# A change to a kernel

A Trainium2 kernel in raw Bass. Each change is traced through the code before it is run; then its result is given, and at the end why.

## The inputs

From the reference program:

~~~python
D_MODEL = 1024
BATCH = 1
SEQ = 512
DEPTH = 2
HEAD_DIM = 64
SB_HEADS = 8
SB_WIDTH = SB_HEADS * HEAD_DIM
SB_BLOCK = 128
LRU_WIDTH = 512
LRU_BLOCKS = 8
LRU_BLOCK_DIM = LRU_WIDTH // LRU_BLOCKS
LRU_C = 8.0
CONV_WIDTH = 4
AB_IN_WIDTH = 3 * SB_WIDTH + 2 * LRU_WIDTH
AB_MIX_WIDTH = SB_WIDTH + LRU_WIDTH
SWA_HEADS = 16
SWA_KV_HEADS = 4
SWA_GROUP = SWA_HEADS // SWA_KV_HEADS
SWA_WINDOW = 128
C_IN_WIDTH = (SWA_HEADS + 2 * SWA_KV_HEADS) * HEAD_DIM
C_MIX_WIDTH = SWA_HEADS * HEAD_DIM
ROPE_THETA = 10000.0
N_EXPERTS = 16
N_GROUPS = 4
GROUP_SIZE = N_EXPERTS // N_GROUPS
TOP_K = 2
D_FF = 512
PLE_DIM = 256
N_EVEN = (DEPTH + 1) // 2
N_ODD = DEPTH // 2
DEEPNORM_ALPHA = (2 * DEPTH) ** 0.25
DEEPNORM_BETA = (8 * DEPTH) ** -0.25
LN_EPS = 1e-5
kernel_name = "hybrid_sb_lru_swa_grouped_moe_deepnorm"
~~~

The reference program's inputs, by name, type and shape:

~~~text
x: float32 [1, 512, 1024]
p: float32 [2, 1, 512, 256]
positions: int32 [1, 512]
w_in_ab: float32 [1, 1024, 2560]
w_out_ab: float32 [1, 1024, 1024]
conv_w: float32 [1, 4, 512]
conv_b: float32 [1, 512]
lru_w_r: float32 [1, 8, 64, 64]
lru_b_r: float32 [1, 512]
lru_w_i: float32 [1, 8, 64, 64]
lru_b_i: float32 [1, 512]
lru_lambda: float32 [1, 512]
w_qkv_c: float32 [1, 1024, 1536]
w_out_c: float32 [1, 1024, 1024]
sinks_c: float32 [1, 16]
ln_mix_g: float32 [2, 1024]
ln_mix_b: float32 [2, 1024]
ln_ffn_g: float32 [2, 1024]
ln_ffn_b: float32 [2, 1024]
w_router: float32 [1024, 16]
b_router: float32 [16]
exp_w_gate: float32 [2, 16, 1024, 512]
exp_w_up: float32 [2, 16, 1024, 512]
exp_w_down: float32 [2, 16, 512, 1024]
ple_w_proj: float32 [2, 256, 1024]
ple_w_gate: float32 [2, 1024, 1024]
ple_b_gate: float32 [2, 1024]
~~~

## The kernel

This version passes the check below. Parts that the changes do not touch are left out, as marked.

~~~python
import concourse.bass as bass
from concourse import mybir
from contextlib import ExitStack
F32 = mybir.dt.float32
BF16 = mybir.dt.bfloat16
I32 = mybir.dt.int32
ALU = mybir.AluOpType
ACT = mybir.ActivationFunctionType
AX = mybir.AxisListType
P = 128
D = 1024
S = 512
DEPTH = 2
NT = S // P
DC = D // P
# ... lines 16 to 22 left out
NE, NG, GS = 16, 4, 4
# ... lines 24 to 29 left out
SLOTS = 6
SLOT_W = DC * 512
WINDOWS = S // P
L_IN = 0
L_OUT = (5, 61)
L_MOE = (7, 63)
L_PLE = (55, 111)
# ... lines 37 to 44 left out
def trunk(nc, x, p, positions, w_in_ab, w_out_ab, conv_w, conv_b, lru_w_r, lru_b_r, lru_w_i,
# ... lines 46 to 48 left out
    with ExitStack() as ctx:
        def sb(name, shape, dt=F32):
            return ctx.enter_context(nc.sbuf_tensor(name, shape, dt))
        def sem(name):
            return ctx.enter_context(nc.semaphore(name))
        ring = sb("ring", [P, SLOTS * SLOT_W])
        x_tok = sb("x_tok", [P, NT, D])
        xT = sb("xT", [P, DC, S])
        vec_mix = sb("vec_mix", [P, 2, D])
        w_bd = sb("w_bd", [P, 2, LC, P])
        work = sb("work", [P, 15360])
# ... lines 60 to 65 left out
        w_rt = sb("w_rt", [P, DC, NE])
# ... lines 67 to 86 left out
        bank = [ctx.enter_context(nc.psum_tensor(f"bank{i}", [P, 512], F32)) for i in range(8)]
        x_dram = [nc.dram_tensor(f"x_rows{i}", [S, D], F32).ap() for i in range(DEPTH)]
        y_dram = [[nc.dram_tensor(f"y_rows{i}_{w}", [NE * P, D], F32).ap() for w in range(WINDOWS)] for i in range(DEPTH)]
        def wk(at, n):
            return work[:, at:at + n]
        def slot(n):
            s = n % SLOTS
            return ring[:, s * SLOT_W:(s + 1) * SLOT_W]
        qT = wk(0, 2048).rearrange("p (c s) -> p c s", c=4)
        kT = wk(2048, 2048).rearrange("p (c s) -> p c s", c=4)
        v0 = wk(4096, 2048).rearrange("p (t n) -> p t n", t=NT)
        gr = wk(6144, 2048).rearrange("p (c s) -> p c s", c=LC)
        xr = wk(8192, 2048).rearrange("p (c s) -> p c s", c=LC)
        xc = wk(10240, 2048).rearrange("p (c s) -> p c s", c=LC)
        gi = wk(12288, 2048).rearrange("p (c s) -> p c s", c=LC)
        r_t = wk(14336, 512)
        r_d = wk(14848, 512)
        rows = work[0:36, 0:P]
        pos_row = work[32:36, P:2 * P].bitcast(I32)
        slot_i = wk(14336, P).bitcast(I32)
        turns_i = wk(14848, P).bitcast(I32).rearrange("p (t f) -> p t f", t=NT)
        zb = [wk(8192 + SEGW * i, SEGW) for i in range(3)]
        xT_flat = xT[:, :, :].rearrange("p c s -> p (c s)")
        tb = [wk(12032, SEGW), xT_flat[:, 2048:2048 + SEGW]]
        y_sb = wk(13312, 2048).rearrange("p (t n) -> p t n", t=NT)
        raw = [wk(1280 * i, 1280) for i in range(2)]
        rope_a, rope_b = wk(2560, 1280), wk(3840, 1280)
        rot = [wk(5120 + 1536 * i, 1536) for i in range(2)]
        qT1 = wk(8192, 4096).rearrange("p (c s) -> p c s", c=8)
        kT1 = wk(12288, 2048).rearrange("p (c s) -> p c s", c=4)
        v1 = wk(14336, 1024).rearrange("p (t n) -> p t n", t=NT)
        sc = [wk(1024 * i, 1024).rearrange("p (h s) -> p h s", h=GRP) for i in range(2)]
        pT1 = [wk(2048 + 1024 * i, 1024).rearrange("p (j n) -> p j n", j=2) for i in range(2)]
        y_sw = [wk(4096 + 1024 * i, 1024) for i in range(2)]
        vec_ffn = wk(0, 2048).rearrange("p (k n) -> p k n", k=2)
        b_ple = wk(2048, 1024)
        p_tok = wk(3072, 1024).rearrange("p (t n) -> p t n", t=NT)
        pT = wk(4096, 1024).rearrange("p (c s) -> p c s", c=2)
        xe = [wk(5120 + 1024 * i, 1024) for i in range(2)]
        xeT = [wk(7168 + 1024 * i, 1024).rearrange("p (c s) -> p c s", c=DC) for i in range(2)]
        hh = [wk(9216 + 512 * i, 512) for i in range(2)]
        hT = [wk(10240 + 512 * i, 512) for i in range(2)]
        th = [wk(11264 + 512 * i, 512) for i in range(2)]
        yy = [wk(12288 + 1024 * i, 1024) for i in range(2)]
# ... lines 131 to 140 stand in the diff
        s_vffn = sem("ln_ffn_loaded")
        s_p = sem("p_loaded")
        s_posn = sem("positions_loaded")
        s_posf = sem("positions_cast")
        ring_full = [sem(f"ring_full{i}") for i in range(SLOTS)]
# ... lines 146 to 151 left out
        tr_out = sem("transposed_copied")
# ... lines 153 to 183 left out
        lg_full = sem("logits_summed")
        s_lg = sem("logits_shifted")
        s_ex = sem("router_exp_ready")
# ... lines 187 to 189 left out
        id_full = sem("table_summed")
        s_idx = sem("table_ready")
# ... lines 192 to 207 left out
        s_yg = [sem(f"y_rows_gathered{i}") for i in range(2)]
        s_y1 = sem("y1_scaled")
        s_comb = sem("combined")
        pg_full = sem("ple_gate_summed")
        s_pg = sem("ple_gate_biased")
        s_pt = sem("ple_tanh_ready")
        s_pp = sem("ple_proj_read")
# ... lines 215 to 232 left out
        ov = {(i, w): [sem(f"ov_{n}_{i}_{w}") for n in ("enter", "loaded", "step", "written", "dve", "y_gathered", "x_gathered")]
              for i in range(DEPTH) for w in range(1, WINDOWS)}
        block = ctx.enter_context(nc.Block())
        def wait(eng, s, v):
            if not (isinstance(v, int) and v <= 0):
                eng.wait_ge(s, v)
        def overflow(eng, i, body, stored=()):
            eng.wait_ge(s_most, i + 1)
            most = eng.value_load(most_i[0:1, 0:1], min_val=0, max_val=S)
            for w in range(1, WINDOWS):
                with eng.If(most > w * P):
                    enter = ov[i, w][0]
                    for s in stored:
                        eng.wait_ge(s, 16 * (NE // 2) * (i + 1))
                    eng.drain().then_inc(enter, 1)
                    eng.wait_ge(enter, 5)
                    body(i, w)
            return most
        OV_ROUTE = 3
        OV = 10
        OV_NAMES = ("xeT", "xeT_out", "gu", "tanh", "silu", "h", "hT", "hT_out", "y", "y_out")
# ... lines 254 to 260 stand in the diff
                        return op_full, 8 * i + 7 + n - L_OUT[i]
                    if L_MOE[i] <= n < L_MOE[i] + 3 * NE:
                        e, k = divmod(n - L_MOE[i], 3)
                        return (g_full, u_full, ye_full)[k], (NE * i + e + 1) * (2 if k == 2 else 1)
                    if L_PLE[i] <= n < L_PLE[i] + 3:
                        return pg_full, 8 * i + min(7 + n - L_PLE[i], 8)
                if L_QKV <= n < L_QKV + 3:
                    return qkv_full, 3 * (NT - 1) + n - L_QKV + 1
                return proj_full, 4 * (n - L_IN + 1)
            def load(n, src, j=0, e_dst=None):
                if n >= SLOTS:
                    s, v = last_use(n - SLOTS)
                    if not isinstance(j, int):
                        v = (4 if s is ye_full else 2) * j + v
                    sp.wait_ge(s, v)
                dst = slot(n)[:, 0:e_dst] if e_dst else slot(n)
                sp.dma_start(dst.rearrange("p (c n) -> p c n", c=src.shape[1]), src)\
                  .then_inc(ring_full[n % SLOTS], 16)
            def cols(w, a):
                return w[:, a:a + 512].rearrange("(p c) n -> p c n", c=DC)
            def out_cols(w, a):
                return w[:, a:a + 512].rearrange("(c p) n -> p c n", c=DC)
            def experts(i):
                def expert_src(e):
                    sel = (lambda w: w[i, e]) if isinstance(e, int) else \
                          (lambda w: w[i, bass.ds(e, 1)].rearrange("o k n -> (o k) n"))
                    return (sel(exp_w_gate).rearrange("(p c) n -> p c n", c=DC),
                            sel(exp_w_up).rearrange("(p c) n -> p c n", c=DC),
                            sel(exp_w_down).rearrange("(p c) n -> p c n", c=FC))
                return expert_src
            def moe(i):
                src = experts(i)
                for e in range(2):
                    for k, s in enumerate(src(e)):
                        load(L_MOE[i] + 3 * e + k, s)
                with sp.Fori(0, NE // 2 - 1) as j:
                    for b in range(2, 4):
                        for k, s in enumerate(src(2 * j + b)):
# ... lines 299 to 325 stand in the diff
            n_tr = [0]
            def weights(n, j=0):
                pe.wait_ge(ring_full[n % SLOTS], 16 * (n // SLOTS + 1 + j) if isinstance(j, int) else 16 * j + 16 * (n // SLOTS + 1))
                return slot(n).rearrange("p (c n) -> p c n", n=512)
            def turn4(src):
                n = n_tr[0]
                wait(pe, tr_out, n - 1)
                for k in range(4):
                    last = tr(bank[n % 2][:, k * P:(k + 1) * P], src(k), ident[:, :])
                last.then_inc(tr_full, 1)
                n_tr[0] += 1
            def turn_x(t):
                for a in range(2):
                    turn4(lambda k: x_tok[:, t, 4 * a + k::DC])
# ... lines 340 to 356 stand in the diff
                    if kind < 4:
                        last = mm(o[:, :], w[:, c, j * P:(j + 1) * P], xT[:, c, :], start=c == 0, stop=c == DC - 1)
                    else:
                        last = mm(o[:, :], xT[:, c, j * P:(j + 1) * P], w[:, c, :], start=c == 0, stop=c == DC - 1)
                last.then_inc(proj_full, 1)
                if n in (8, 10, 12, 14):
# ... lines 363 to 367 left out
                    for k in range(2):
                        wait(pe, gate_out, 2 * c - 1 + k)
                        mm(bank[6 + k][:, :], w_bd[:, k, c, :], xc[:, c, :], start=True, stop=True).then_inc(gate_full, 1)
            def z_scores(h):
                r, c = HD * (h % 2), h // 2
                wait(pe, z_out, h)
                for kt in (0, 1, 3, 2):
                    o = SEG[kt]
                    b, o = bank[2 + o // 512], o % 512
                    last = mm(b[:, o:o + S - kt * P], kT[r:r + HD, c, kt * P:(kt + 1) * P], qT[r:r + HD, c, kt * P:S],
                              start=True, stop=True)
                last.then_inc(z_full, 1)
            def after_sums(h):
                pe.wait_ge(s_spm, h + 1)
                wait(pe, s_arg, h)
                t = tb[h % 2]
                for kt in (0, 1, 3, 2):
                    b, o = bank[5 + SEG[kt] // 512], SEG[kt] % 512
                    for k2 in range(kt, NT):
                        width = S - k2 * P
                        last = mm(b[:, o + (k2 - kt) * P:o + (k2 - kt) * P + width],
# ... lines 389 to 391 left out
            def weigh(h):
                pe.wait_ge(s_wm, h + 1)
                wait(pe, y_out, h - 1)
                for qt in range(NT):
                    for kt in range(qt + 1):
                        o = SEG[kt] + (qt - kt) * P
                        last = mm(bank[h % 2][:, qt * HD:(qt + 1) * HD], zb[h % 3][:, o:o + P],
# ... lines 399 to 412 left out
            def out_proj(i, t):
                for n in range(2):
                    K = 8 * i + 2 * t + n
                    w = weights(L_OUT[i] + n)
                    wait(pe, op_out, K - 3)
                    for c in range(DC):
                        src = gr[:, c - 4, :] if i == 0 and c >= 4 else xT[:, c, :]
                        last = mm(bank[2 + K % 4][:, :], src[:, t * P:(t + 1) * P], w[:, c, :], start=c == 0, stop=c == DC - 1)
                    last.then_inc(op_full, 1)
# ... lines 422 to 432 stand in the diff
                for e in range(NE):
                    for t in range(NT):
                        last = mm(bank[4][:, 2 * e:2 * e + 2], onehot[t][:, e, :], tok_id[:, t, :], start=t == 0, stop=t == NT - 1)
                last.then_inc(done, 1)
            def router(i):
# ... lines 438 to 449 stand in the diff
                        mm(bank[3][:, t * NE:(t + 1) * NE], (stri_bf if t2 == t else ones_bf)[:, :], mask_bf[:, t2, :],
                           start=t2 == 0, stop=t2 == t)
                for t in range(NT):
                    last = mm(bank[3][:, NT * NE:(NT + 1) * NE], ones_bf[:, :], mask_bf[:, t, :], start=t == 0, stop=t == NT - 1)
                last.then_inc(rk_full, 1)
                table_sums(id_full, s_onehot, i + 1)
            def experts(i):
                N0 = NE * i
                L = L_MOE[i]
                def turn_xe(half, par, E):
                    b = bank[1 - half]
                    for k in range(4):
                        last = tr(b[:, k * P:(k + 1) * P], xe[par][:, 4 * half + k::DC], ident[:, :])
                    last.then_inc((xa_full, xb_full)[half], 1)
                def gate_up(par, E, n, j):
                    pe.wait_ge(xa_out, E + 1)
                    pe.wait_ge(xb_out, E + 1)
                    wait(pe, s_h, E - 1)
                    for k in range(2):
                        w = weights(n + k, j)
                        for c in range(DC):
                            last = mm(bank[2 + 2 * par + k][:, :], xeT[par][:, c, :], w[:, c, :], start=c == 0, stop=c == DC - 1)
# ... lines 472 to 477 left out
                def down(par, E, n, j, half):
                    if half == 0:
                        pe.wait_ge(ht_out, E + 1)
                        weights(n, j)
                    w = slot(n).rearrange("p (c n) -> p c n", n=D)
                    wait(pe, ye_out, 2 * E - 1 + half)
                    for c in range(FC):
                        last = mm(bank[6 + half][:, :], hT[par][:, c * P:(c + 1) * P], w[:, c, half * 512:(half + 1) * 512],
# ... lines 486 to 511 left out
                    step(0, 2 * j + (N0 + 2), L + 6, j, False, False, 16 * j + (G0 + 32))
                step(1, N0 + NE - 1, L + 3 * (NE - 1), 0, False, True, 0)
                turn_hidden(1, N0 + NE - 1)
                down(1, N0 + NE - 1, L + 3 * NE - 1, 0, 0)
# ... lines 516 to 521 stand in the diff
                        pe.wait_ge(step, OV * e + (at[name] - 1))
                    before("xeT")
                    pe.wait_ge(loaded, 48 * e + 48)
                    pe.wait_ge(ov[i, w][6], 16 * e + 16)
                    for c in range(DC):
                        last = tr(bank[c // 4][:, (c % 4) * P:(c % 4 + 1) * P], xe[0][:, c::DC], ident[:, :])
                    last.then_inc(step, 1)
# ... lines 529 to 535 stand in the diff
                        last = tr(bank[0][:, c * P:(c + 1) * P], hh[0][:, c::FC], ident[:, :])
                    last.then_inc(step, 1)
# ... lines 538 to 565 stand in the diff
            def qkv():
                xT_ready()
                for t in range(NT + 1):
                    if t < NT:
                        for n in range(3):
                            K = 3 * t + n
                            w = weights(L_QKV + n)
                            wait(pe, qkv_out, K - 5)
                            for c in range(DC):
                                last = mm(bank[2 + K % 6][:, :], xT[:, c, t * P:(t + 1) * P], w[:, c, :], start=c == 0, stop=c == DC - 1)
# ... lines 576 to 580 left out
            def scores(u):
                b, kv = divmod(u, SWA_KV)
                wait(pe, sc_out, u - 1)
                lo = (b - 1) * P if b else 0
                for g in range(GRP):
# ... lines 586 to 588 left out
                    last = mm(o, qT1[r:r + HD, h // 2, b * P:(b + 1) * P], kT1[r:r + HD, kv, lo:(b + 1) * P], start=True, stop=True)
                last.then_inc(sc_full, 1)
            def swa():
                xT_ready()
                scores(0)
                for u in range(SWA_KV * NT):
# ... lines 595 to 599 left out
                    pe.wait_ge(tr_out, n_tr[0])
                    wait(pe, pt_cur, u)
                    wait(pe, pt_prev, u - SWA_KV)
# ... lines 603 to 609 left out
                    wait(pe, pv_out, u - 1)
                    for g in range(GRP):
                        for j in js:
                            last = mm(bank[6 + u % 2][:, g * HD:(g + 1) * HD], pT1[u % 2][:, j, g * P:(g + 1) * P],
# ... lines 614 to 619 left out
            for i in range(DEPTH):
# ... lines 621 to 623 left out
                xT_ready()
# ... lines 625 to 629 left out
                overflow(pe, i, window)
                ple_and_turn(i)
        @block.scalar
        def _(act):
            A = nc.scalar.activation
            n_tr, n_seq = [0], [0]
            def link(inst):
                inst.then_inc(s_act, 1)
                n_seq[0] += 1
                act.wait_ge(s_act, n_seq[0])
            def copy_out(dst, view="p (c s) -> p c s", **kw):
                n = n_tr[0]
                act.wait_ge(tr_full, n + 1)
                A(dst, bank[n % 2][:, :].rearrange(view, **kw), ACT.Copy).then_inc(tr_out, 1)
                n_tr[0] += 1
            def copy_x(t):
                for a in range(2):
                    copy_out(xT[:, 4 * a:4 * a + 4, t * P:(t + 1) * P], c=4)
            act.dma_start(pos_row, positions[0].rearrange("(t p) -> t p", p=P)).then_inc(s_posn, 16)
            for k, v in enumerate((conv_b, lru_b_r, lru_b_i, lru_lambda)):
                act.dma_start(rows[LC * k:LC * k + LC, :], v[0].rearrange("(c p) -> c p", p=P)).then_inc(s_small, 16)
            act.dma_start(rows[16:32, :], conv_w[0].rearrange("w (c p) -> (w c) p", p=P)).then_inc(s_small, 16)
# ... lines 652 to 654 left out
            for k, w in enumerate((lru_w_r, lru_w_i)):
# ... lines 656 to 658 left out
            act.dma_start(w_rt[:, :, :], w_router.rearrange("(p c) e -> p c e", c=DC)).then_inc(s_bd, 16)
# ... lines 660 to 662 left out
            A(lru_p[:, 0:4, :], bank[0][:, 0:16].rearrange("p (k c) -> p k c", k=4), ACT.Copy)
            A(conv_p[:, :, :], bank[0][:, 16:32].rearrange("p (w c) -> p w c", w=4), ACT.Copy)
            A(route[:, 0:4], bank[0][:, 32:36], ACT.Copy).then_inc(tr_out, 1)
            n_tr[0] += 1
            for t in range(NT):
                copy_x(t)
            act.wait_ge(s_lrup, 1)
            A(lru_p[:, 5, :], lru_p[:, 5, :], ACT.Exp).then_inc(s_lrup, 1)
            act.wait_ge(s_ang, 2)
            A(cos_t[:, :, :], cos_t[:, :, :], ACT.Sin).then_inc(s_rope, 1)
            A(sin_t[:, 1, :, :], sin_t[:, 1, :, :], ACT.Sin).then_inc(s_rope, 1)
            for n in range(20):
                kind, j = n // 4, n % 4
                act.wait_ge(proj_full, n + 1)
                dst = ((xr, gr, qT, kT, v0)[kind])[:, j, :]
                A(dst, bank[2 + n % 4][:, :], ACT.Gelu_apprx_tanh if kind == 1 else ACT.Copy).then_inc(proj_out, 1)
                if n in (9, 11, 13, 15):
# ... lines 680 to 683 left out
                    wait(act, s_u2, c)
                    A(r_t, bank[6][:, :], ACT.Tanh, scale=0.5, bias=lru_p[:, 1, c:c + 1]).then_inc(gate_out, 1)
                    act.wait_ge(gate_full, 2 * c + 2)
                    A(gi[:, c, :], bank[7][:, :], ACT.Tanh, scale=0.5, bias=lru_p[:, 2, c:c + 1]).then_inc(gate_out, 1)
                    act.wait_ge(gate_out, 2 * c + 1)
                    A(r_t, r_t, ACT.Tanh, scale=lru_p[:, 4, c:c + 1], bias=lru_p[:, 4, c:c + 1]).then_inc(s_T, 1)
            act.wait_ge(s_u2, LC)
            A(gi[:, :, :], gi[:, :, :], ACT.Sqrt, scale=-1.0).then_inc(s_sq, 1)
            def z_copy(h):
                act.wait_ge(z_full, h + 1)
                wait(act, y_full, h - 2)
                for b, (o, n) in enumerate(((0, 512), (512, 512), (1024, 256))):
                    last = A(zb[h % 3][:, o:o + n], bank[2 + b][:, 0:n], ACT.Copy, scale=HD ** -0.5)
                last.then_inc(z_out, 1)
            def log1p_exp(h):
                act.wait_ge(s_neg, h + 1)
                link(A(tb[h % 2], tb[h % 2], ACT.Exp))
                A(tb[h % 2], tb[h % 2], ACT.Ln, bias=1.0).then_inc(s_ln1p, 1)
# ... lines 702 to 704 left out
            for h in range(SBH):
# ... lines 706 to 709 left out
                A(zb[h % 3], zb[h % 3], ACT.Exp).then_inc(s_w, 1)
            for t in range(NT):
                copy_out(xT[:, 0:4, t * P:(t + 1) * P], c=4)
            def normalize(i, kind, t):
                act.wait_ge(s_nb, 4 * (2 * i + kind) + t + 1)
                A(x_tok[:, t, :], x_tok[:, t, :], ACT.Identity, scale=lnp[:, t, 1:2], bias=lnp[:, t, 2:3]).then_inc(s_xn, 1)
            def norm_and_copy(i):
                for t in range(NT + 1):
                    if t < NT:
                        normalize(i, 0, t)
                    if t >= 1:
                        act.wait_ge(s_xln, 8 * i + t)
                        act.dma_start(x_dram[i][(t - 1) * P:t * P, :], x_tok[:, t - 1, :]).then_inc(s_xd, 16)
                        copy_x(t - 1)
            def moe_loads(i):
# ... lines 725 to 727 left out
                act.dma_start(vec_ffn[:, 1, :], ln_ffn_b[i].partition_broadcast(P)).then_inc(s_vffn, 16)
                act.dma_start(b_ple, ple_b_gate[i].partition_broadcast(P)).then_inc(s_vffn, 16)
                if i + 1 < DEPTH:
                    act.wait_ge(s_xln, 8 * i + 4)
# ... lines 732 to 742 stand in the diff
                    act.wait_ge(g_full, E + 1)
                    wait(act, s_h, E - 1)
                    A(th[par], bank[2 + 2 * par][:, :], ACT.Tanh, scale=0.5).then_inc(s_th, 1)
                def xe_copy(half, par, E):
                    act.wait_ge((xa_full, xb_full)[half], E + 1)
                    A(xeT[par][:, 4 * half:4 * half + 4, :], bank[1 - half][:, :].rearrange("p (c s) -> p c s", c=4), ACT.Copy)\
                        .then_inc((xa_out, xb_out)[half], 1)
                def y_copy(half, par, E, wr):
                    act.wait_ge(ye_full, 2 * E + 1 + half)
                    if half == 0:
                        wait(act, y_wr[par], wr)
                    A(yy[par][:, half * 512:(half + 1) * 512], bank[6 + half][:, :], ACT.Copy).then_inc(ye_out, 1)
# ... lines 755 to 782 left out
            def window(i, w):
                step, written = ov[i, w][2:4]
                def expert(e, peeled):
# ... lines 786 to 788 left out
                    for k in range(2):
                        last = A(xeT[0][:, 4 * k:4 * k + 4, :], bank[k][:, :].rearrange("p (c s) -> p c s", c=4), ACT.Copy)
                    last.then_inc(step, 1)
                    before("tanh")
                    A(th[0], bank[2][:, :], ACT.Tanh, scale=0.5).then_inc(step, 1)
# ... lines 794 to 796 left out
                    for k in range(2):
                        last = A(yy[0][:, k * 512:(k + 1) * 512], bank[6 + k][:, :], ACT.Copy)
# ... lines 799 to 806 left out
            def ple(i):
                def tanh(k):
                    act.wait_ge(s_pg, 8 * i + k + 1)
                    A(gt[k % 2], gt[k % 2], ACT.Tanh, scale=0.5).then_inc(s_pt, 1)
                def after(t):
                    if i + 1 < DEPTH:
                        copy_x(t)
                    else:
                        act.wait_ge(s_px, 8 * i + 2 * t + 2)
                        act.dma_start(out[0, t * P:(t + 1) * P, :], x_tok[:, t, :]).then_inc(s_out, 16)
                def scale_and_norm(t):
                    act.wait_ge(s_yg[t % 2], 32 * (2 * i + t // 2 + 1))
                    A(yg[t % 2][:, 0, :], yg[t % 2][:, 0, :], ACT.Copy, scale=wgt[:, 0, t:t + 1]).then_inc(s_y1, 1)
# ... lines 820 to 832 stand in the diff
                    if t < NT:
                        wait(act, s_rot, t - 1)
                        for n in range(3):
                            K = 3 * t + n
                            act.wait_ge(qkv_full, K + 1)
                            b = bank[2 + K % 6]
                            if n < 2:
                                A(raw[t % 2][:, n * 512:(n + 1) * 512], b[:, :], ACT.Copy).then_inc(qkv_out, 1)
                            else:
                                A(raw[t % 2][:, 1024:1280], b[:, 0:256], ACT.Copy)
                                A(v1[:, t, :], b[:, 256:512], ACT.Copy).then_inc(qkv_out, 1)
# ... lines 844 to 848 left out
            def swa():
                def probs(u):
# ... lines 851 to 854 left out
                    for g in range(GRP):
                        A(sc[u % 2][:, g, lo:], sc[u % 2][:, g, lo:], ACT.Exp, bias=m[:, 4 + g:5 + g], accum_out=m[:, 8 + g:9 + g])
                    A(m[:, 12:16], m[:, 12:16], ACT.Exp).then_inc(s_pr, 1)
                probs(0)
                for u in range(SWA_KV * NT):
                    act.wait_ge(pt_full, u + 1)
                    A(pT1[u % 2][:, 1, :], bank[1][:, :], ACT.Copy).then_inc(pt_cur, 1)
                    if u + 1 < SWA_KV * NT:
                        probs(u + 1)
                    if u % SWA_KV == SWA_KV - 1:
                        b = u // SWA_KV
                        for a in range(2):
                            copy_out(xT[:, 4 * a:4 * a + 4, b * P:(b + 1) * P], c=4)
            for i in range(DEPTH):
# ... lines 869 to 875 left out
                overflow(act, i, window, y_wr)
# ... lines 877 to 879 left out
        def _(dve):
            V = nc.vector
            n_seq = [0]
            def link(inst):
                inst.then_inc(s_dve, 1)
                n_seq[0] += 1
                dve.wait_ge(s_dve, n_seq[0])
            dve.wait_ge(s_posn, 16)
            V.tensor_copy(rows[32:36, :], pos_row).then_inc(s_posf, 1)
            dve.wait_ge(tr_out, 1)
# ... lines 890 to 947 left out
            def softplus(h):
                z, t = zb[h % 3], tb[h % 2]
                dve.wait_ge(z_out, h + 1)
                wait(dve, c_full, h - 1)
# ... lines 952 to 954 left out
            def argument(h):
                dve.wait_ge(c_full, h + 1)
                for b, (o, n) in enumerate(((0, 512), (512, 512), (1024, 256))):
# ... lines 958 to 973 left out
            def ln_stats(i, kind, t):
                for k in range(2):
                    last = V.bn_stats(st[:, t, k, :], x_tok[:, t, k * 512:(k + 1) * 512])
# ... lines 977 to 979 left out
            def ln_bias(i, kind, t):
                dve.wait_ge(s_rstd, 4 * (2 * i + kind) + t + 1)
                V.scalar_tensor_tensor(lnp[:, t, 2:3], mv[:, t, 0:1], -1.0, lnp[:, t, 1:2], ALU.mult, ALU.mult).then_inc(s_nb, 1)
            def ln_scale(i, kind, t, g):
                dve.wait_ge(s_xn, 4 * (2 * i + kind) + t + 1)
                V.tensor_tensor(x_tok[:, t, :], x_tok[:, t, :], g, ALU.mult).then_inc(s_xg, 1)
            def add_and_norm(i):
                dve.wait_ge(s_vmix, 32 * (i + 1))
                for t in range(NT):
                    for n in range(2):
                        K = 8 * i + 2 * t + n
                        dve.wait_ge(op_full, K + 1)
                        xs = x_tok[:, t, n * 512:(n + 1) * 512]
                        last = V.scalar_tensor_tensor(xs, xs, ALPHA, bank[2 + K % 4][:, :], ALU.mult, ALU.add).then_inc(op_out, 1)
# ... lines 994 to 1003 left out
            def table(link=link):
                sums = bank[4][:, 0:2 * NE].rearrange("p (e k) -> p e k", k=2)
                link(V.tensor_copy(route[:, 192:224], bank[4][:, 0:2 * NE]))
# ... lines 1007 to 1018 stand in the diff
                v3 = lambda a: a.rearrange("p (g x) -> p g x", x=GS)
                t3 = lambda a: a.rearrange("p (t e) -> p t e", t=NT)
                g1, g2, mk, gsum, geq, ohg, m1, m2 = (tmp(16) for _ in range(8))
                gm, p1, p2, den = (tmp(4) for _ in range(4))
# ... lines 1023 to 1025 left out
                def first_max(src3, mx, oh3, t3_, c3, mk_, n, key_):
                    link(V.tensor_reduce(mx, src3, AX.X, ALU.max))
                    link(V.tensor_tensor(t3_, src3, over(mx, n), ALU.is_equal))
                    link(V.tensor_tensor(c3, t3_, key_, ALU.mult))
# ... lines 1030 to 1036 stand in the diff
                dve.wait_ge(s_ex, i + 1)
                link(V.tensor_reduce(den, te, AX.X, ALU.add))
                link(V.reciprocal(den, den))
                link(V.tensor_tensor(te, te, over(den, NE), ALU.mult))
                first_max(gx, g1, v3(oh1), v3(t1), v3(c1), mk, GS, key)
                link(V.scalar_tensor_tensor(pr2, oh1, -4.0, pr, ALU.mult, ALU.add))
# ... lines 1043 to 1057 left out
                dve.wait_ge(rk_full, i + 1)
                link(V.tensor_copy(rk, bank[3][:, 0:64]))
                link(V.tensor_reduce(m1[:, 0:1], bank[3][:, 64:80], AX.X, ALU.max))
                V.tensor_copy(most_i[:, :], m1[:, 0:1]).then_inc(s_most, 1)
# ... lines 1062 to 1067 stand in the diff
                    link(V.tensor_tensor(t1, t1, pr2, ALU.add))
                for k, oh in enumerate((oh1, oh2)):
                    link(V.tensor_tensor(pr2, t1, oh, ALU.mult))
                    link(V.tensor_reduce(p1, t3(pr2), AX.X, ALU.add))
                    link(V.tensor_copy(pos_i[:, 0, k, :], p1))
                    for w in range(1, WINDOWS):
# ... lines 1074 to 1081 stand in the diff
                    dve.wait_ge(ht_full, E + 1)
                    V.tensor_copy(hT[par], bank[0][:, :]).then_inc(ht_out, 1)
                def hidden(par, E):
                    dve.wait_ge(s_th, E + 1)
# ... lines 1086 to 1098 left out
            def window(i, w):
                step, own = ov[i, w][2], ov[i, w][4]
                def link_1(inst):
                    inst.then_inc(own, 1)
                    dve.wait_ge(own, 1)
                def link_2(inst):
                    inst.then_inc(own, 1)
                    dve.wait_ge(own, 2)
                one_hots(w, link_1).then_inc(step, 1)
                dve.wait_ge(step, 2)
                table(link_2).then_inc(step, 1)
                with dve.Fori(0, NE) as e:
# ... lines 1111 to 1117 left out
                    V.tensor_copy(hT[0], bank[0][:, :]).then_inc(step, 1)
                dve.wait_ge(step, OV * NE + OV_ROUTE)
            def combine_and_ple(i):
                dve.wait_ge(s_vffn, 48 * (i + 1))
                def combine(t):
                    y = yg[t % 2]
                    dve.wait_ge(s_y1, NT * i + t + 1)
                    link(V.scalar_tensor_tensor(y[:, 0, :], y[:, 1, :], wgt[:, 1, t:t + 1], y[:, 0, :], ALU.mult, ALU.add))
                    V.scalar_tensor_tensor(x_tok[:, t, :], x_tok[:, t, :], ALPHA, y[:, 0, :], ALU.mult, ALU.add).then_inc(s_comb, 1)
                    dve.wait_ge(s_comb, NT * i + t + 1)
                    ln_stats(i, 1, t)
                    ln_bias(i, 1, t)
                    ln_scale(i, 1, t, vec_ffn[:, 0, :])
                def biased(t, n):
                    K = 8 * i + 2 * t + n
                    dve.wait_ge(pg_full, K + 1)
                    wait(dve, s_px, K - 1)
                    V.tensor_tensor(gt[n], bank[2 + K % 4][:, :], b_ple[:, n * 512:(n + 1) * 512], ALU.add).then_inc(s_pg, 1)
                def gated(t, n):
                    K = 8 * i + 2 * t + n
                    dve.wait_ge(s_pt, K + 1)
                    V.scalar_tensor_tensor(gt[n], gt[n], 1.0, bank[6 + n][:, :], ALU.add, ALU.mult).then_inc(s_pp, 1)
                    dve.wait_ge(s_pp, K + 1)
# ... lines 1141 to 1153 stand in the diff
                    r = raw[t % 2]
                    dve.wait_ge(qkv_out, 3 * t + 3)
                    if t >= 2:
                        dve.wait_ge(tr_full, TR_QKV + 3 * (t - 1))
# ... lines 1158 to 1167 left out
            def swa():
                def softmax_in(u):
# ... lines 1170 to 1173 left out
                    wait(dve, pt_full, u - 1)
                    for k in range(2):
                        src = bank[2 + 2 * (u % 2) + k][:, :].rearrange("p (h s) -> p h s", h=2)
                        last = V.scalar_tensor_tensor(s_[:, k::2, lo:], src[:, :, lo:], HD ** -0.5,
# ... lines 1178 to 1202 left out
            for i in range(DEPTH):
# ... lines 1204 to 1209 left out
                overflow(dve, i, window)
                combine_and_ple(i)
        @block.gpsimd
        def _(pool):
            G = nc.gpsimd
            n_seq = [0]
            def link(inst):
                inst.then_inc(s_pool, 1)
                n_seq[0] += 1
                pool.wait_ge(s_pool, n_seq[0])
            def select(ap, op, fill, base, pattern, mult):
                return G.affine_select(out=ap, in_=ap, pattern=pattern, compare_op=op, fill=fill, base=base, channel_multiplier=mult)
# ... lines 1222 to 1262 left out
            def ln_parts(i, kind, t, b):
                K = 4 * (2 * i + kind) + t + 1
                pool.wait_ge(s_ve, K)
                G.tensor_tensor(lnp[:, t, 1:2], lnp[:, t, 0:1], mhalf[:, :], ALU.pow).then_inc(s_rstd, 1)
                pool.wait_ge(s_xg, K)
                G.tensor_tensor(x_tok[:, t, :], x_tok[:, t, :], b, ALU.add).then_inc(s_xln, 1)
            def gather(dst, rows, index, done, **bound):
                G.indirect_dma_start(dst, None, rows, bass.IndirectOffsetOnAxis(ap=index, axis=0), **bound).then_inc(done, 16)
            def experts(i):
                N0 = NE * i
                pool.wait_ge(s_idx, i + 1)
# ... lines 1274 to 1278 left out
            def window(i, w):
                _, loaded, step = ov[i, w][:3]
# ... lines 1281 to 1285 left out
            def combine(i, most):
                for s in y_wr:
                    pool.wait_ge(s, 16 * (NE // 2) * (i + 1))
                def rows(t):
                    wait(pool, s_comb, NT * i + t - 1 if t >= 2 else 0)
                    for w in range(1, WINDOWS):
                        with pool.If(most > w * P):
                            for k in range(2):
                                gather(yg[t % 2][:, k, :], y_dram[i][w], pos_i[:, w, k, t:t + 1], ov[i, w][5],
                                       bounds_check=NE * P - 1, oob_is_err=False)
                            pool.wait_ge(ov[i, w][5], 32 * (t + 1))
                    for k in range(2):
                        gather(yg[t % 2][:, k, :], y_dram[i][0], pos_i[:, 0, k, t:t + 1], s_yg[t % 2],
                               bounds_check=NE * P - 1, oob_is_err=False)
                rows(0)
                rows(1)
                for t in range(NT):
                    ln_parts(i, 1, t, vec_ffn[:, 1, :])
                    if t + 2 < NT:
                        rows(t + 2)
            def rope():
                for t in range(NT):
# ... lines 1308 to 1310 left out
                    wait(pool, s_rot, t)
# ... lines 1312 to 1341 left out
~~~

## The check

Each version is built for the chip and then run in the instruction-level simulator with its race detector on. The run must end, and the outputs must be finite and agree with the reference within bounds. A version can fail by a data race, a semaphore race, a deadlock, NaN or inf, wrong values, a read of memory that it has not written, or a refusal by the build. The simulator fills memory that was never written with NaN and refuses most reads of bytes that still belong to an earlier tile.

## Change 1, to the kernel above

~~~diff
--- before.py
+++ after.py
@@ -131,10 +131,12 @@
         onehot = [wk(10240 + 1024 * t, 1024).bitcast(BF16).rearrange("p (e s) -> p e s", e=NE) for t in range(NT)]
         yg = [wk(5120 + 2048 * i, 2048).rearrange("p (k n) -> p k n", k=2) for i in range(2)]
         gt = [wk(9216 + 512 * i, 512) for i in range(2)]
+        r_probs = wk(14336, 64)
         rsel = route[:, 0:64].rearrange("p (t e) -> p t e", t=NT)
         rwin = route[:, 64:128].rearrange("p (t e) -> p t e", t=NT)
         wgt = route[:, 128:136].rearrange("p (k t) -> p k t", k=2)
-        s_x = sem("x_loaded")
+        s_x = [sem(f"x_loaded{t}") for t in range(NT)]
+        s_w0 = sem("first_weights_loaded")
         s_small = sem("small_loaded")
         s_bd = sem("gates_loaded")
         s_vmix = sem("ln_mix_loaded")
@@ -254,7 +256,10 @@
         at = {n: OV_ROUTE + k + 1 for k, n in enumerate(OV_NAMES)}
         @block.sync
         def _(sp):
-            sp.dma_start(x_tok[:, :, :], x[0].rearrange("(t p) d -> p t d", p=P)).then_inc(s_x, 16)
+            for t in range(NT):
+                sp.dma_start(x_tok[:, t, :], x[0, t * P:(t + 1) * P, :]).then_inc(s_x[t], 16)
+            sp.wait_ge(s_posn, 16)
+            sp.wait_ge(s_small, 16 * 5)
             def last_use(n):
                 for i in range(DEPTH):
                     if L_OUT[i] <= n < L_OUT[i] + 2:
@@ -299,27 +304,34 @@
                             load(L_MOE[i] + 3 * b + k, s, j)
                 def window(i, w):
                     _, loaded, step = ov[i, w][:3]
+                    own = L_PLE[i] + 3
                     for k in range(3):
-                        sp.dma_start(slot(k), src(0)[k].rearrange("p c n -> p (c n)")).then_inc(loaded, 16)
+                        sp.dma_start(slot(own + k), src(0)[k].rearrange("p c n -> p (c n)")).then_inc(loaded, 16)
                     with sp.Fori(1, NE) as e:
                         sp.wait_ge(step, OV * e + OV_ROUTE)
                         for k, s in enumerate(src(e)):
-                            sp.dma_start(slot(k), s.rearrange("p c n -> p (c n)")).then_inc(loaded, 16)
+                            sp.dma_start(slot(own + k), s.rearrange("p c n -> p (c n)")).then_inc(loaded, 16)
                     sp.wait_ge(step, OV * NE + OV_ROUTE)
                 return window
-            for k, a in enumerate((1536, 2048, 0, 512, 1024)):
-                load(L_IN + k, cols(w_in_ab[0], a))
+            for j in range(4):
+                w = w_in_ab[0][:, 1536 + j * P:1536 + (j + 1) * P].rearrange("(p c) n -> p c n", c=DC)
+                sp.dma_start(slot(L_IN).rearrange("p (c n) -> p c n", c=DC)[:, :, j * P:(j + 1) * P], w)\
+                  .then_inc(s_w0 if j < 3 else ring_full[L_IN], 16)
+            for k, a in enumerate((2048, 0, 512, 1024)):
+                load(L_IN + 1 + k, cols(w_in_ab[0], a))
             for i in range(DEPTH):
                 if i == 1:
+                    for s in s_yg:
+                        sp.wait_ge(s, 32 * 2)
                     for k in range(3):
                         load(L_QKV + k, cols(w_qkv_c[0], 512 * k))
                 for k in range(2):
                     load(L_OUT[i] + k, out_cols((w_out_ab, w_out_c)[i][0], 512 * k))
                 window = moe(i)
-                overflow(sp, i, window)
                 for k in range(2):
                     load(L_PLE[i] + k, cols(ple_w_gate[i], 512 * k))
                 load(L_PLE[i] + 2, ple_w_proj[i].rearrange("(c p) n -> p c n", c=2), e_dst=2048)
+                overflow(sp, i, window)
         @block.tensor
         def _(pe):
             mm, tr = nc.tensor.matmul, nc.tensor.transpose
@@ -340,17 +352,21 @@
             def xT_ready():
                 pe.wait_ge(tr_out, n_tr[0])
             pe.wait_ge(s_ident, 1)
-            pe.wait_ge(s_x, 16)
             pe.wait_ge(s_small, 16 * 5)
             pe.wait_ge(s_posf, 1)
             tr(bank[0][:, 0:36], rows, ident[0:36, 0:36]).then_inc(tr_full, 1)
             n_tr[0] += 1
             for t in range(NT):
+                pe.wait_ge(s_x[t], 16)
                 turn_x(t)
             xT_ready()
             for n in range(20):
                 kind, j = n // 4, n % 4
-                w = weights(L_IN + kind)
+                if n < 3:
+                    pe.wait_ge(s_w0, 16 * 3)
+                    w = slot(L_IN).rearrange("p (c n) -> p c n", n=512)
+                else:
+                    w = weights(L_IN + kind)
                 o = bank[2 + n % 4]
                 wait(pe, proj_out, n - 3)
                 for c in range(DC):
@@ -422,11 +438,20 @@
             def turn_normed(i, kind, t):
                 pe.wait_ge(s_xln, 4 * (2 * i + kind) + t + 1)
                 turn_x(t)
+            def logits(i, t):
+                for c in range(DC):
+                    last = mm(bank[6][:, t * NE:(t + 1) * NE], xT[:, c, t * P:(t + 1) * P], w_rt[:, c, :],
+                              start=c == 0, stop=c == DC - 1)
+                if t == NT - 1:
+                    last.then_inc(lg_full, 1)
             def out_and_turn(i):
-                for t in range(NT + 1):
+                for t in range(NT + 2):
                     if t < NT:
                         out_proj(i, t)
-                    if t >= 1:
+                    if t >= 2:
+                        xT_ready()
+                        logits(i, t - 2)
+                    if 1 <= t <= NT:
                         turn_normed(i, 0, t - 1)
             def table_sums(done, ready, value):
                 pe.wait_ge(ready, value)
@@ -438,12 +463,6 @@
                 pe.wait_ge(s_p, 16 * (i + 1))
                 for b in range(2):
                     turn4(lambda k: p_tok[:, 2 * b + k % 2, (k // 2) * P:(k // 2 + 1) * P])
-                xT_ready()
-                for t in range(NT):
-                    for c in range(DC):
-                        last = mm(bank[2][:, t * NE:(t + 1) * NE], xT[:, c, t * P:(t + 1) * P], w_rt[:, c, :],
-                                  start=c == 0, stop=c == DC - 1)
-                last.then_inc(lg_full, 1)
                 pe.wait_ge(s_mask, i + 1)
                 for t in range(NT):
                     for t2 in range(t + 1):
@@ -516,6 +535,7 @@
                 down(1, N0 + NE - 1, L + 3 * NE - 1, 0, 1)
             def window(i, w):
                 _, loaded, step = ov[i, w][:3]
+                own = L_PLE[i] + 3
                 table_sums(step, step, 1)
                 with pe.Fori(0, NE) as e:
                     def before(name):
@@ -529,7 +549,7 @@
                     before("gu")
                     for k in range(2):
                         for c in range(DC):
-                            last = mm(bank[2 + k][:, :], xeT[0][:, c, :], slot(k)[:, c * 512:(c + 1) * 512], start=c == 0, stop=c == DC - 1)
+                            last = mm(bank[2 + k][:, :], xeT[0][:, c, :], slot(own + k)[:, c * 512:(c + 1) * 512], start=c == 0, stop=c == DC - 1)
                     last.then_inc(step, 1)
                     before("hT")
                     for c in range(FC):
@@ -538,28 +558,34 @@
                     before("y")
                     for k in range(2):
                         for c in range(FC):
-                            last = mm(bank[6 + k][:, :], hT[0][:, c * P:(c + 1) * P], slot(2)[:, c * D + k * 512:c * D + (k + 1) * 512],
+                            last = mm(bank[6 + k][:, :], hT[0][:, c * P:(c + 1) * P], slot(own + 2)[:, c * D + k * 512:c * D + (k + 1) * 512],
                                       start=c == 0, stop=c == FC - 1)
                     last.then_inc(step, 1)
                 pe.wait_ge(step, OV * NE + OV_ROUTE)
             def ple_and_turn(i):
+                def gate(t, n):
+                    K = 8 * i + 2 * t + n
+                    w = weights(L_PLE[i] + n)
+                    wait(pe, s_pg, K - 3)
+                    for c in range(DC):
+                        last = mm(bank[2 + K % 4][:, :], xT[:, c, t * P:(t + 1) * P], w[:, c, :], start=c == 0, stop=c == DC - 1)
+                    weights(L_PLE[i] + 2)
+                    w = slot(L_PLE[i] + 2)[:, 0:2048].rearrange("p (c n) -> p c n", c=2)
+                    wait(pe, s_pp, K - 1)
+                    for c in range(2):
+                        last = mm(bank[6 + n][:, :], pT[:, c, t * P:(t + 1) * P], w[:, c, n * 512:(n + 1) * 512],
+                                  start=c == 0, stop=c == 1)
+                    last.then_inc(pg_full, 1)
+                turn_normed(i, 1, 0)
                 for t in range(NT + 1):
                     if t < NT:
-                        turn_normed(i, 1, t)
                         xT_ready()
-                        for n in range(2):
-                            K = 8 * i + 2 * t + n
-                            w = weights(L_PLE[i] + n)
-                            wait(pe, s_pg, K - 3)
-                            for c in range(DC):
-                                last = mm(bank[2 + K % 4][:, :], xT[:, c, t * P:(t + 1) * P], w[:, c, :], start=c == 0, stop=c == DC - 1)
-                            weights(L_PLE[i] + 2)
-                            w = slot(L_PLE[i] + 2)[:, 0:2048].rearrange("p (c n) -> p c n", c=2)
-                            wait(pe, s_pp, K - 1)
-                            for c in range(2):
-                                last = mm(bank[6 + n][:, :], pT[:, c, t * P:(t + 1) * P], w[:, c, n * 512:(n + 1) * 512],
-                                          start=c == 0, stop=c == 1)
-                            last.then_inc(pg_full, 1)
+                        gate(t, 0)
+                        if t + 1 < NT and t < 1:
+                            turn_normed(i, 1, t + 1)
+                        gate(t, 1)
+                    if 1 <= t < NT - 1:
+                        turn_normed(i, 1, t + 1)
                     if i + 1 < DEPTH and t >= 1:
                         pe.wait_ge(s_px, 8 * i + 2 * t)
                         turn_x(t - 1)
@@ -732,11 +758,10 @@
                     act.dma_start(vec_mix[:, 0, :], ln_mix_g[i + 1].partition_broadcast(P)).then_inc(s_vmix, 16)
                     act.dma_start(vec_mix[:, 1, :], ln_mix_b[i + 1].partition_broadcast(P)).then_inc(s_vmix, 16)
             def router(i):
+                act.wait_ge(s_lg, i + 1)
+                A(r_probs, r_probs, ACT.Exp).then_inc(s_ex, 1)
                 for b in range(2):
                     copy_out(pT[:, :, b * 256:(b + 1) * 256], c=2)
-                act.wait_ge(s_lg, i + 1)
-                ex = work[:, 5120:5184]
-                A(ex, ex, ACT.Exp).then_inc(s_ex, 1)
             def experts(i):
                 N0 = NE * i
                 def tanh(par, E):
@@ -820,13 +845,14 @@
                     normalize(i, 1, t)
                 scale_and_norm(0)
                 copy_x(0)
+                scale_and_norm(1)
+                copy_x(1)
                 for t in range(NT):
-                    if t + 1 < NT:
-                        scale_and_norm(t + 1)
                     tanh(2 * t)
                     tanh(2 * t + 1)
-                    if t + 1 < NT:
-                        copy_x(t + 1)
+                    if t + 2 < NT:
+                        scale_and_norm(t + 2)
+                        copy_x(t + 2)
                     after(t)
             def qkv():
                 for t in range(NT + 1):
@@ -1007,12 +1033,11 @@
                 two = route[:, 192:224].rearrange("p (e k) -> p e k", k=2)
                 return V.tensor_tensor(idx_i[:, :], two[:, :, 0], two[:, :, 1], ALU.add)
             def router(i):
-                base = 5120
-                off = [base]
+                off = [14336 + 64]
                 def tmp(n):
                     off[0] += n
                     return work[:, off[0] - n:off[0]]
-                pr = tmp(64)
+                pr = r_probs
                 te = pr.rearrange("p (t e) -> p t e", t=NT)
                 gx = pr.rearrange("p (g x) -> p g x", x=GS)
                 t1, c1, oh1, oh2, pr2, rk = (tmp(64) for _ in range(6))
@@ -1030,7 +1055,7 @@
                     link(V.tensor_reduce(mk_, c3, AX.X, ALU.max))
                     link(V.tensor_tensor(oh3, c3, over(mk_, n), ALU.is_equal))
                 dve.wait_ge(lg_full, i + 1)
-                link(V.tensor_tensor(te, bank[2][:, 0:NT * NE].rearrange("p (t e) -> p t e", t=NT),
+                link(V.tensor_tensor(te, bank[6][:, 0:NT * NE].rearrange("p (t e) -> p t e", t=NT),
                                      b_rt[:, :].unsqueeze(1).to_broadcast([P, NT, NE]), ALU.add))
                 link(V.tensor_reduce(gm, te, AX.X, ALU.max))
                 V.tensor_tensor(te, te, over(gm, NE), ALU.subtract).then_inc(s_lg, 1)
@@ -1062,6 +1087,8 @@
                 link(V.scalar_tensor_tensor(rsel, t3(rk), 1.0, t3(c1), ALU.add, ALU.mult))
                 link(V.tensor_scalar(rsel, rsel, 1.0, None, ALU.subtract))
                 one_hots(0).then_inc(s_onehot, 1)
+                dve.wait_ge(id_full, i + 1)
+                table().then_inc(s_idx, 1)
                 link(V.tensor_tensor(t3(t1), t3(rk), e_base[:, :].unsqueeze(1).to_broadcast([P, NT, NE]), ALU.add))
                 for w in range(1, WINDOWS):
                     link(V.tensor_scalar(pr2, rk, float(w * P), float((NE - 1) * P), ALU.is_ge, ALU.mult))
@@ -1074,8 +1101,6 @@
                         link(V.tensor_scalar(p1, p1, float(-NE * P), None, ALU.add))
                         link(V.tensor_scalar(p2, p1, 0.0, float(8 * NE * P), ALU.is_lt, ALU.mult))
                         link(V.tensor_tensor(pos_i[:, w, k, :], p1, p2, ALU.add))
-                dve.wait_ge(id_full, i + 1)
-                table().then_inc(s_idx, 1)
             def experts(i):
                 N0 = NE * i
                 def hT_copy(par, E):
@@ -1141,13 +1166,14 @@
                     xs = x_tok[:, t, n * 512:(n + 1) * 512]
                     return V.scalar_tensor_tensor(xs, gt[n], 0.5, xs, ALU.mult, ALU.add).then_inc(s_px, 1)
                 combine(0)
+                combine(1)
                 for t in range(NT):
-                    if t + 1 < NT:
-                        combine(t + 1)
                     biased(t, 0)
                     biased(t, 1)
                     gated(t, 0)
                     gated(t, 1)
+                    if t + 2 < NT:
+                        combine(t + 2)
             def qkv():
                 dve.wait_ge(s_rope, 3)
                 for t in range(NT):
~~~

### Trace

1. Hunks in order.
   - Names: `r_probs` at work 14336..14399; `s_x` becomes four semaphores; `s_w0` is new.
   - sync start: four x DMAs, then waits on `s_posn` and `s_small`.
   - sync window: slots `own+k`; the first weight is split in four; a wait on `s_yg`; PLE loads move before `overflow`.
   - PE start: `s_x[t]`, `s_w0`.
   - PE: `logits` into bank 6 inside `out_and_turn`; the router loses `xT_ready()` and the logits in bank 2.
   - PE window slots; `ple_and_turn` is reordered.
   - ACT router: Exp goes before the two `pT` copies. ACT ple is reordered.
   - DVE: router scratch moves to 14336; logits are read from bank 6; `table()` goes before the `pos_i` work; combine order changes.

2. Start. `s_small` gets four vector DMAs plus conv_w, which is 80, issued by ACT with no earlier wait, so sync passes. The j=0..2 weight DMAs raise `s_w0` to 48, and n=0..2 wait for the full 48. For n=3, `weights(0)` waits `ring_full[0]` for 16, exactly the j=3 DMA, and reads only columns 384..511. `load(6)` reuses slot 0 after `proj_full` 4. The counts close.

3. Do window slots meet the preloaded PLE weights? For i=0, PLE 55,56,57 use slots 1,2,3, and own=58 gives 4,5,0. The last expert is 52,53,54, also slots 4,5,0, and PE has finished it before its `drain` and the `enter` count of 5. For i=1, PLE 111..113 use 3,4,5 and own=114 gives 0,1,2, the slots of 108..110. The PLE loads wait on expert 14 (49,50,51), which needs no window. QKV 58..60 is loaded after the window's final wait. Closed.

4. `s_yg` at 64: each parity gets 32 at two values of t in layer 0. Those gathers need no QKV weight, so there is no cycle.

5. Logits. At t=2 PE does `out_proj(2)`, `xT_ready()`, `logits(0)`, then turns tile 1. `n_tr` then covers tile 0's two turns. ACT's `copy_x(0)` sits behind `normalize(1)`, which needs `out_proj(1)`, already issued. At t=5 `logits(3)` raises `lg_full`. The xT columns are the normalized ones, and `out_proj` has read the old ones before each turn. Each 8-matmul group finishes before the next start, so clearing has_written bits harms no open sum, by the Trainium skill's PSUM page.

6. Bank 6 before logits: the layer 0 users are `after_sums`, read before the weights that feed y. The layer 1 users are the PV sums, needed for the y turns into xT. DVE's read follows `lg_full`, and expert `down` needs `ht_out`, later on DVE. Closed.

7. Scratch: 14400 + 6·64 + 8·16 + 4·4 = 14928, below 15360. `onehot` ends at 14336 and so does `yy[1]`. `y_sb` and `v1` are read by PE before `lg_full`. Closed.

8. `s_idx` now comes before `pos_i`. Does Pool read `pos_i` too early? Pool's combine waits on `y_wr`, which follows y_copy, `down` and `ht_out`. DVE issues `hT_copy` after the linked `pos_i` writes. Closed, and `wgt` goes the same way if it is written within the router. Gathers into `xe` at 5120 no longer meet scratch.

9. The removed router block. The old PE order was two `turn4` of p_tok (one into bank 0, one into bank 1), `xT_ready()`, logits. That `xT_ready()` waited for `tr_out` to count both pT copies. Old ACT also did both copies before raising `s_ex`. Both orders are gone. What now stops PE from rewriting banks 0 and 1?

10. New PE after the turns: `wait_ge(s_mask)`, ranks in bank 3, `rk_full`, `table_sums` after `s_onehot`, then experts. The second turn waits only for `tr_out` n-1, met by earlier turns. `s_mask` and `s_onehot` come from DVE, which took `s_ex` from ACT. ACT now raises `s_ex` at Exp and only afterwards runs `copy_out(pT...)`, reading `bank[n % 2]`. So this chain covers neither copy.

11. Next writer: `turn_xe` has `b = bank[1 - half]`, four transposes and an increment, with no wait printed inside. Its data chain is DVE `s_idx`, Pool gather, `xe`. `s_xd` comes from ACT DMAs in `norm_and_copy`, before the copies. `xa_out` and `xb_out` for the new expert follow the write. Earlier-expert counts were reached before ACT's router in layer 1, and are zero in layer 0. No printed edge joins ACT's pT reads to PE's writes. The step driver and the first calls (486 to 511) are left out, and so are Pool's lines 1274 to 1278, so a direct `tr_out` wait there would not show.

12. Does anything else cover it? `gate_up` waits come after `turn_xe`, and `xT_ready()` in ple is far later. In time the copies are short beside DVE's router and a gather, so values would likely stay right. However, the Trainium skill's PSUM page makes same-bank access by two engines software's duty, guarded by semaphore.

13. PLE. PE turns: 0, 1, 2, x0, 3, x1, x2, x3. ACT copies: 0, 1, 2, x0, 3, x1, x2, x3. They match. PE turn 2 needs `combine(2)`, behind `gated(0,1)`, which needs `pg_full` 2 and tanh 1, both earlier. Turn 3 needs `combine(3)`, behind `gated(1,1)`, after `gate(1,1)`. Pool `rows(2)` waits for `combine(0)`. `turn_x(0)` follows both gates that read xT tile 0. For i=1 the x turns drop out on both sides. No deadlock.

14. pT itself: PE reads it in ple after `xT_ready()`, whose count includes both copies, so the data is safe.

15. Weighing: slots, logits, scratch, `pos_i` and the PLE order all close. The one open place is banks 0 and 1 between ACT's pT copies and the first `turn_xe`, where both former orders were removed and no printed wait replaces them. The forecast is a race on PSUM in layer 0, first met at the start of the experts, with the left-out driver lines as the remaining doubt.

Verdict before the run: it fails with a data race (chance of passing: 40 in 100).

### Result

The version failed with a data race.

~~~text
PsumBankConflict: PSUM bank conflict (core 0): PE WRITE(bank1) and the earlier Activation READ(bank1) both use PSUM bank 1, partitions 0-31, and nothing orders them: the earlier instruction is Activation instruction #138 and engine PE is only synchronized with Activation instructions through #137.
Prior Instruction I-4131 : ACT Activation wait:S[transposed]>=22 out=[dt.float32@work_set+4096:[[15360, 128], [512, 2], [1, 256]]] in=[dt.float32@bank1_set:[[512, 128], [1, 512]], 0, 1, 0] func=ActivationFunctionType.Copy  update:S[transposed_copied]++1
Current Instruction I-1170 :  PE Matmult wait:S[xe_gathered0]>=16 out=[dt.float32@bank1_set:[[512, 128], [1, 128]]] in=[dt.float32@ident_set:[[128, 128], [1, 128]], dt.float32@work_set+5120:[[15360, 128], [8, 128]]] start_tensor_calc=True stop_tensor_calc=True is_transpose=True tile_size=(128, 128) tile_position=(0, 0) 
~~~

## Trying a fix

Step 11 found it. The PE write is `turn_xe(0, ...)` into bank 1 after `xe_gathered0`; Activation #138, waiting for `transposed` 22 and writing work+4096, is ACT's first `pT` copy. Bank 0 has the same gap with the second copy, in both layers.

~~~diff
--- before.py
+++ after.py
@@ -473,4 +473,5 @@
                 last.then_inc(rk_full, 1)
                 table_sums(id_full, s_onehot, i + 1)
+                xT_ready()
             def experts(i):
                 N0 = NE * i
~~~

`xT_ready()` makes PE wait for `tr_out` 23 in layer 0, which counts both `pT` copies, before any expert transpose; layer 1 gets the same with its own count. No cycle: those copies need only the two PE turns and `s_lg`, which follows `lg_full`, all issued earlier. No count or space changes. The remaining risk is a second fault hidden behind the first, in the reordered PLE or window lines. Chance of passing: 88 in 100.

The patched version passed the check.

The run confirms that `xT_ready()` after `table_sums` closes the reported conflict and that no second fault shows in the simulator; the patched version was not run on a chip. It cures the fault and keeps the whole change. It holds PE only before the expert transposes, after the rank and table sums. The same line serves both layers and both banks, though no run tested them apart.

## Why change 1 failed

Two engines that use one PSUM bank in the same 32-partition quadrant need an order between them. That is the checker's rule, and the Trainium skill's page on PSUM agrees: the hardware neither arbitrates nor stalls, and a collision gives wrong reads. Before the change, `xT_ready()` and the Exp placed after the copies supplied that order. On a chip the DVE chain and the gather leave the copy much time, so an actual overlap is possible but unlikely; not run.

The trace in hindsight. The forecast was right. Steps 9 to 11 decided it: both old orders gone, the second turn's wait of n-1, and `b = bank[1 - half]` unguarded. Recounted, the transposes before the router number 1 + 8 + 4 + 8 = 21, so index 21 falls in bank 1 and index 22 in bank 0. Neither bank has a printed edge, as step 11 says. The message shows the gap for bank 1 in layer 0 only; for bank 0 and for layer 1 it is inferred, because the driver lines are left out.

Step 6 is false in its lists of bank 6 users. For layer 0 it names only `after_sums`, but the gate matmuls write `bank[6 + k]` too. For layer 1 it names only the PV sums, but before those logits bank 6 is also used by layer 0's expert `down`, `bank[6 + half]`, by layer 0's PLE projection, `bank[6 + n]`, whose reads are ordered through `s_px` before `turn_x`, and by `qkv`, whose `bank[2 + K % 6]` is bank 6 at K = 4 and 10. The checker reported no fault at any of these in the patched version.

Steps 11 and 15 left the left-out driver and Pool lines in doubt; the message settles that no wait there orders the first `pT` copy. Step 12's "values would likely stay right" is a guess, not run. The patched version supports the closed doubts on logits, scratch and PLE order under the checker.

To carry over. When a change moves a signal ahead of PSUM copies on one engine and removes the consumer's wait on those copies, recount which copies each remaining wait covers before the next write to the same banks.
